# A change to a kernel

A Trainium2 kernel in Tile. Each change is traced through the code before it is run; then its result is given, and at the end why.

## The inputs

From the reference program:

~~~python
D_MODEL = 1024
BATCH = 1
SEQ = 256
DEPTH = 2
F32 = jnp.float32
PLE_DIM = 256
EPS = 1e-6
NEG = -1e30
TINY = 1e-30
SSD_W = D_MODEL
SSD_HEAD_DIM = 64
SSD_H = SSD_W // SSD_HEAD_DIM
SSD_G = 2
SSD_HG = SSD_H // SSD_G
SSD_N = 128
SSD_CONV = 5
SSD_XBC = SSD_W + 2 * SSD_G * SSD_N
SSD_CHUNK = 64
HG_W = D_MODEL
HG_HEAD_DIM = 128
HG_H = HG_W // HG_HEAD_DIM
HG_CHUNK = 16
ML_W = D_MODEL
ML_HEAD_DIM = 128
ML_H = ML_W // ML_HEAD_DIM
ML_CHUNK = 64
N_BRANCH = 3
D_FF = 2816
FFN_CONV = 3
IN_SIZES = (SSD_W, SSD_XBC, 2 * SSD_H,
            HG_W, 2 * HG_W, HG_W, HG_W,
            ML_W, ML_W, ML_W, 2 * ML_H, 2 * ML_H, ML_W,
            N_BRANCH * D_MODEL)
N_IN = sum(IN_SIZES)
DEPTH_2 = 1
MIX_WIDTH = D_MODEL
ATTN_WIDTH = MIX_WIDTH // 2
POOL_WIDTH = MIX_WIDTH - ATTN_WIDTH
N_DIFF_HEADS = 4
DIFF_HEAD_DIM = ATTN_WIDTH // (2 * N_DIFF_HEADS)
DIFF_VALUE_DIM = 2 * DIFF_HEAD_DIM
ROT_DIM = DIFF_HEAD_DIM // 4
ROPE_THETA = 500000.0
Q_BLOCK = 128
TOP_K_IN_GROUP = 2
def setup_inputs(seed=0):
    out = dict(first_inputs(seed))
    for name, value in second_inputs(seed + 1).items():
        if name != "x":
            out[name + "_2"] = value
    return out
def setup_inputs(seed=0):
    import zlib
    import numpy as np
    out = dict(_drawn_inputs(seed))
    spreads = {}
    factors = {'ssd_d': 6.849,
     'ssd_norm_g': 3.826,
     'hg_lb_raw': 5.278,
     'hg_norm_g': 6.539,
     'ml_i_bias': 8.0,
     'ml_norm_g': 7.413,
     'norm_ffn_g': 2.998,
     'ffn_conv_b': 3.005,
     'norm1_g_2': 8.0,
     'lambda_q1_2': 8.0,
     'lambda_k1_2': 8.0,
     'lambda_q2_2': 3.501,
     'lambda_k2_2': 8.0,
     'subln_g_2': 8.0,
     'pool_scale_2': 4.29,
     'norm2_g_2': 6.824,
     'b_router_group_2': 8.0,
     'b_router_expert_2': 8.0,
     'final_g_2': 2.957}
    for name, (base, spread) in spreads.items():
        noise = np.random.default_rng([zlib.crc32(name.encode()), seed]).standard_normal(out[name].shape)
        drawn = base * np.exp(spread * noise) if base else spread * noise
        out[name] = jnp.asarray(drawn.astype(out[name].dtype))
    for name, factor in factors.items():
        out[name] = (out[name] * factor).astype(out[name].dtype)
    return out
~~~

## The kernel

This version passes the check below. Parts that the changes do not touch are left out, as marked.

~~~python
import math
from contextlib import ExitStack
import numpy as np
import concourse.bass as bass
import concourse.tile as tile
from concourse import mybir
from concourse._compat import with_exitstack
F32 = mybir.dt.float32
F32R = mybir.dt.float32r
BF = mybir.dt.bfloat16
U8 = mybir.dt.uint8
AF = mybir.ActivationFunctionType
OP = mybir.AluOpType
D = 1024
S = 256
T = 256
NH = 16
DEPTH = 2
N_FF = 22
UB = 8
# ... lines 21 to 27 stand in the diff
EPS = 1e-6
TINY = 1e-30
BIG = 1e30
VEC_L = [("mix_g", 8), ("conv_w", 60), ("conv_b", 12), ("ssd_d", 8), ("ssd_g", 8), ("hg_g", 8), ("ml_g", 8),
         ("ffn_g", 8), ("fconv_w", 132), ("fconv_b", 44), ("sbias", 1), ("alog", 32)]
VEC_G = [("lb", 32), ("fin_g", 8), ("b_ada", 48), ("n1_g", 8), ("subln", 1), ("pscale", 4), ("n2_g", 8),
         ("out_g", 8), ("b_r", 36), ("lam", 4), ("c", 8)]
N_EXP = 32
CAP = 64
LAMBDA_INIT = 0.8 - 0.6 * math.exp(-0.3 * 0)
def raw_unit(e, u):
    return u in RAW_UNITS and e < N_EXP - 1
def offsets(spec):
    out, at = {}, 0
# ... lines 42 to 45 left out
VO, NV = offsets(VEC_L)
# ... lines 47 to 62 left out
def consts():
# ... lines 64 to 69 left out
    for h in (1, 2, 4, 8, 16, 32, 64):
        lv.append(((r // (2 * h)) == (c // (2 * h))) & ((r // h) != (c // h)))
    return np.ascontiguousarray(cm), np.ascontiguousarray(np.stack(lv, 1).astype(f))
def consts2():
# ... lines 74 to 88 left out
    for w in (2, 4, 8, 16):
        left = w // 2
        n = np.clip(at + w - left, 0, S) - np.clip(at - left, 0, S)
        rc.append(np.broadcast_to(1.0 / n[None, :], (128, S)))
# ... lines 93 to 96 left out
SPLITS = [("z", 1024), ("xbc", 1536), ("dt", 32), ("gq", 1024), ("gf", 2048), ("gi", 1024), ("gg", 1024),
          ("mq", 1024), ("mk", 1024), ("mv", 1024), ("mi", 16), ("mf", 16), ("mo", 1024), ("gate", 3072)]
WO, _ = offsets(SPLITS)
def layer_order():
    o = [("small",) if n == "small" else ("S", n, a * 128, (b - a) * 128) for n, a, b in XZ]
# ... lines 102 to 113 left out
def pack_layer(i, l):
# ... lines 115 to 122 left out
    units, small = [], None
    for e in layer_order():
        if e[0] == "S":
            units.append(_units(_blocks(part(*e[1:]))))
        elif e[0] == "M":
            units.append(_moving(part(*e[1:])))
        elif e[0] == "R":
            units.append(_units(_blocks(rest[e[1]])))
        else:
            s = np.concatenate([part("dt", 0, 32), part("mi", 0, 16), part("mf", 0, 16)], 1)
            small = s.reshape(8, 128, 64).transpose(1, 0, 2).reshape(128, 512)
    return np.concatenate(units, 0), np.ascontiguousarray(small)
R_UNITS = {"brs": 8, "brh": 8, "brm": 8, "wout": 8, "up": 44, "down": 22, "ple": 2, "pleg": 8}
def layout(i):
    f = np.float32
    out = {}
    out["xT"] = np.ascontiguousarray(i["x"][0].T.reshape(8, 128, S).transpose(1, 0, 2))
    out["pT"] = np.ascontiguousarray(i["p"][:, 0].transpose(0, 2, 1).reshape(DEPTH, 2, 128, S).transpose(0, 2, 1, 3))
    vecs = []
    for l in range(DEPTH):
        c = {}
        c["mix_g"] = _cols(i["norm_mix_g"][l])
# ... lines 145 to 157 left out
        vecs.append(np.concatenate([c[n] for n, _ in VEC_L], 1))
# ... lines 159 to 167 left out
    out["vecG"] = np.ascontiguousarray(np.concatenate([g[n] for n, _ in VEC_G], 1))
# ... lines 169 to 186 left out
class Stream:
    def __init__(self, nc, pool, plan, n_raw=5, n_hi=5, n_lo=4, ahead=2):
        self.nc, self.pool, self.plan = nc, pool, plan
        self.n_raw, self.n_hi, self.n_lo, self.ahead = n_raw, n_hi, n_lo, ahead
        self.loaded, self.begun, self.done, self.at = 0, 0, 0, 0
        self.raw, self.hi, self.pair = {}, {}, {}
        self.blk, self.pos = None, UB
        self.ring, self.slot, self.deep = set(), None, 0
    def load(self):
        i = self.loaded
        _, ap, w = self.plan[i]
        if len(self.ring) < self.n_raw:
            t = self.pool.tile([128, UW], F32, name="w_raw", bufs=self.n_raw)
            self.ring.add(i)
        else:
            t = self.slot()
        self.nc.sync.dma_start(t[:, :w], ap)
        self.raw[i] = t
        self.loaded += 1
    def begin(self):
        i = self.begun
        self.begun += 1
        if not self.plan[i][0].startswith("f"):
            w = self.plan[i][2]
            hi = self.hi[i] = self.pool.tile([128, UW], F32R, name="w_hi", bufs=self.n_hi)
            self.nc.scalar.copy(hi[:, :w], self.raw[i][:, :w])
    def end(self):
# ... lines 214 to 218 left out
        if i not in self.hi:
            self.pair[i] = raw
            return
        hi = self.hi.pop(i)
        lo = self.pool.tile([128, UW], F32R, name="w_lo", bufs=self.n_lo)
        self.nc.vector.tensor_sub(lo[:, :w], raw[:, :w], hi[:, :w].bitcast(F32))
        self.pair[i] = (hi, lo)
    def get(self, name, ahead=None):
        i = self.at
        ahead = self.ahead if ahead is None else ahead
# ... lines 229 to 231 left out
        while True:
            while self.loaded < min(n, self.done + self.n_raw + self.deep):
                self.load()
# ... lines 235 to 242 left out
    def fill(self):
        while self.loaded < self.n_raw:
            self.load()
        for _ in range(self.ahead + 1):
            self.begin()
            self.end()
    def block(self, name):
        if self.pos == UB:
            self.blk, self.pos = self.get(name), 0
        hi, lo = self.blk
        sl = slice(self.pos * 128, self.pos * 128 + 128)
        self.pos += 1
        return hi[:, sl], lo[:, sl]
class Multi:
    def __init__(self, net, n, dt=F32):
        self.t = [net.slot(dt) for _ in range((n + 3) // 4)]
    def ch(self, c, n=1):
        o = (c % 4) * T
        return self.t[c // 4][:, o:o + n * T]
class Net:
    def __init__(self, ctx, tc, aps, dbg=None):
        self.tc, self.nc, self.aps, self.dbg = tc, tc.nc, aps, dbg or {}
# ... lines 265 to 272 left out
        for l in range(DEPTH):
            u = 0
            for e in layer_order():
                if e[0] == "small":
                    plan.append((f"small{l}", aps[f"wsm{l}"], 512))
                    continue
                n = R_UNITS[e[1]] if e[0] == "R" else e[3] // 128
                for _ in range(n):
                    plan.append((f"{e[1]}{l}", aps[f"wl{l}"][u], UW))
                    u += 1
        for n, a, b in (("u2", 0, 4), ("v2", 4, 8), ("q2", 8, 16), ("o2", 16, 24)):
            plan += [(n, aps["win2"][u], UW) for u in range(a, b)]
        for e in range(N_EXP + 1):
            if e < N_EXP:
                plan += [(f"e{e}", aps["moe"][e, u], UW) for u in range(8)]
            if e:
                plan += [(f"{'f' if raw_unit(e - 1, u) else 'd'}{e - 1}", aps["moe"][e - 1, u], UW) for u in range(8, 12)]
        self.st = Stream(nc, self.wp, plan)
        self.bgs, self.later, self.par = [], [], []
        self.n_slots = 0
        self.hooks = (2, 6)
        self.st.slot = self.slot
# ... lines 295 to 298 left out
    def tmp(self, name, cols, dt=F32, bufs=2):
        return self.act.tile([128, cols], dt, name=name, bufs=bufs)
    def slot(self, dt=F32):
        self.n_slots += 1
        return self.sp.tile([128, SLOT], dt, name=f"s{self.n_slots}", tag="slot", bufs=N_SLOT)
    def dump(self, name, m):
        name += str(self.l)
        if name in self.dbg:
            if isinstance(m, tuple):
                return
            for c in range(8):
                src = m.ch(c) if isinstance(m, Multi) else m[:, c]
                self.nc.sync.dma_start(self.dbg[name][:, c], src)
    def defer(self, fn):
        self.later.append(fn)
    def chain(self, *fns):
        def run(k):
            fns[k]()
            if k + 1 < len(fns):
                self.defer(lambda: run(k + 1))
        run(0)
    def flush(self, once=False):
        while self.later:
            now, self.later = self.later, []
            for fn in now:
                fn()
            if once:
                break
    def tick(self):
        for g in list(self.bgs):
            try:
                if not next(g):
                    break
            except StopIteration:
                self.bgs.remove(g)
    def sequence(self, gens, n):
        for k in range(n):
            while len(gens) <= k:
                yield True
            yield from gens[k]
    def hook(self):
        self.flush(once=True)
        for g in list(self.par):
            try:
                next(g)
            except StopIteration:
                self.par.remove(g)
        self.tick()
    def drain(self, *gens):
        self.flush()
        while self.bgs and (not gens or any(g in self.bgs or g.gi_frame for g in gens)):
            self.tick()
# ... lines 351 to 353 left out
        t.matmul(out, whi, rlo, start=False, stop=False)
        t.matmul(out, wlo, rhi, start=False, stop=stop)
    def s_proj(self, name, n_oc, rhs, evac, nk=8, first=False, start=0):
        rhi, rlo = rhs
        for oc in range(start, n_oc, 2):
            ps = self.ps()
            if first and oc == 0:
                w = [self.st.get(name, ahead=2) for _ in range(2)]
                for kc in range(nk):
                    for j in range(2):
                        sl = slice(kc * 128, kc * 128 + 128)
                        t = self.nc.tensor
                        o = ps[:, j * T:(j + 1) * T]
                        k = dict(skip_group_check=True)
# ... lines 368 to 373 stand in the diff
                        hi, lo = self.st.block(name)
                        self.mm3(ps[:, j * T:(j + 1) * T], hi, lo, rhi.ch(kc), rlo.ch(kc), kc == 0, kc == nk - 1)
                        if self.st.pos in self.hooks:
                            self.hook()
            self.defer(lambda oc=oc, ps=ps: evac(oc, ps))
    def m_proj(self, name, lhs, evac):
        uhi, ulo = lhs
        ps = [self.ps(), self.ps()]
        for quarter in range(4):
            hi, lo = self.st.get(name)
            for k2 in range(2):
                kc = quarter * 2 + k2
                w = slice(k2 * 512, k2 * 512 + 512)
                for tt in range(2):
                    ts = slice(tt * 128, tt * 128 + 128)
                    t = self.nc.tensor
                    a, b = uhi.ch(kc)[:, ts], ulo.ch(kc)[:, ts]
                    t.matmul(ps[tt], a, hi[:, w], start=kc == 0, stop=False)
                    t.matmul(ps[tt], b, hi[:, w], start=False, stop=False)
                    t.matmul(ps[tt], a, lo[:, w], start=False, stop=kc == 7)
                    if tt == 0:
                        self.hook()
        self.defer(lambda: evac(ps))
    def split(self, src, hi, lo):
        self.nc.scalar.copy(hi, src)
        self.nc.vector.tensor_sub(lo, src, hi.bitcast(F32))
    def split_late(self, src, hi, lo):
        self.chain(lambda: self.nc.scalar.copy(hi, src), lambda: self.nc.vector.tensor_sub(lo, src, hi.bitcast(F32)))
# ... lines 402 to 426 stand in the diff
        lv = self.slot()
        nc.gpsimd.dma_start(lv[:, :896], aps["lvm"].rearrange("p a b -> p (a b)"))
        nc.vector.tensor_copy(self.lvm.rearrange("p a b -> p (a b)"), lv[:, :896])
        self.idb = cp.tile([128, 128], BF, name="idb")
        nc.vector.tensor_copy(self.idb, self.ident)
        self.big = cp.tile([128, 2, 128], BF, name="big")
        nc.vector.tensor_scalar(self.big, self.cm[:, 1:3], BIG, None, op0=OP.mult)
        self.pick = cp.tile([48, 16], F32R, name="pick")
        nc.vector.tensor_add(self.pick, self.ident[:48, 0:16], self.ident[:48, 32:48])
        a0 = self.vg[:, GO["lb"][0]:GO["lb"][0] + 16]
        a1 = self.vg[:, GO["lb"][0] + 16:GO["lb"][0] + 32]
        t = cp.tile([128, 6, 16], F32, name="lbt")
        nc.vector.tensor_max(t[:, 0], a0, a1)
        nc.vector.tensor_sub(t[:, 1], a0, t[:, 0])
# ... lines 441 to 451 left out
        nc.vector.tensor_scalar(self.lb1, self.lb, -1.0, 1.0, op0=OP.mult, op1=OP.add)
    def load_vec(self, l):
        self.vl[l] = self.cp.tile([128, NV], F32, name="vl", bufs=2)
        self.nc.scalar.dma_start(self.vl[l], self.aps["vecL"][l])
    def vec(self, name, k=0, n=1):
        o = VO[name][0] + k
        return self.vl[self.l][:, o:o + n]
    def sum_sq(self, ps, sq, first, last):
        def mm():
            for tt in range(2):
                self.nc.tensor.matmul(ps[:, tt:tt + 1], sq[:, tt * 128:tt * 128 + 128], self.one[:, 0:1],
                                      start=first and tt == 0, stop=last, skip_group_check=True)
        return lambda: self.nc.vector.tensor_add(sq[:, :T], sq[:, :T], sq[:, T:]), mm
    def rstd(self, r, ps, width):
        self.nc.scalar.activation(r, ps, AF.Sqrt, scale=1.0 / width, bias=self.eps)
        self.nc.vector.reciprocal(r, r)
    def wide(self, out, r):
        for tt in range(2):
            self.nc.tensor.matmul(out[:, tt * 128:tt * 128 + 128], r[:, tt:tt + 1].to_broadcast([128, 128]), self.ident,
                                  start=True, stop=True)
    def rms_start(self):
        self.hsum = self.bg()
    def rms_add(self, c, r=True):
        sq = self.tmp("sq", 2 * T)
        self.nc.scalar.activation(sq, self.h2c(c), AF.Square)
        ps = self.hsum[:, :2]
        def end():
            self.hr = self.bg()
            self.wide(self.hr, rt)
        if c == 6 and r:
            rt = self.tmp("rt", 4)[:, :2]
            self.defer(lambda: self.chain(*self.sum_sq(ps, sq, False, True), lambda: self.rstd(rt, ps, D), end))
        else:
# ... lines 485 to 493 stand in the diff
        late = []
        for c in range(8):
            u = self.tmp("u_f", T)
            nc.vector.scalar_tensor_tensor(u, self.h[:, c], g[:, c:c + 1], r, op0=OP.mult, op1=OP.mult)
            if late:
# ... lines 499 to 506 stand in the diff
                self.nc.scalar.copy(dst(oc), ps)
            else:
                self.nc.scalar.mul(dst(oc), ps, scale)
        return ev
# ... lines 511 to 533 stand in the diff
        for p in range(4):
            f, qg = self.slot(), self.slot()
            f3 = f[:, :1024].rearrange("p (d c) -> p d c", d=2)
            self.s_proj(f"gf{l}", 2, u, self.raw_to(lambda oc, f3=f3: f3[:, 1]))
            self.s_proj(f"gf{l}", 2, u, self.raw_to(lambda oc, f3=f3: f3[:, 0]))
            self.s_proj(f"gq{l}", 2, u, self.raw_to(lambda oc, qg=qg: qg[:, 0:512]))
            self.s_proj(f"gg{l}", 2, u, self.raw_to(lambda oc, qg=qg: qg[:, 512:1024]))
            if p % 2 == 0:
                v = self.slot()
                def ev(ps, v=v):
                    for tt in range(2):
                        nc.scalar.copy(v[:, tt * 512:tt * 512 + 512], ps[tt])
                self.m_proj(f"gi{l}", u, ev)
            self.flush()
            hgs.append(self.hgrn(p, f, qg, v, yh))
            if p == 0:
                hg = self.sequence(hgs, 7)
                self.bgs.append(hg)
        def gate():
            g = Multi(self, 8)
            self.s_proj(f"gate{l}", 8, u, self.raw_to(lambda c: g.ch(c, 2)))
            return g
        def branch(n, b, g, yy):
            self.flush()
            for k in range(2):
                nc.scalar.activation(g.t[k][:, :1024], g.t[k][:, :1024], AF.Sigmoid)
            def ev(oc, ps):
# ... lines 561 to 563 left out
                else:
                    t = self.tmp("x2b", 2 * T)
                    nc.vector.tensor_mul(t, ps, g.ch(oc, 2))
                    nc.vector.tensor_add(m, m, t)
                if n == 2:
                    self.defer(lambda: self.split_late(m, mm[0].ch(oc, 2), mm[1].ch(oc, 2)))
            self.s_proj(f"br{b}{l}", 8, yy, ev)
        def ml(hf):
            q, k, v, mo = (self.slot() for _ in range(4))
            self.s_proj(f"mq{l}", 4, u, self.raw_to(lambda c: q[:, c * T:c * T + 2 * T]))
            self.s_proj(f"mk{l}", 4, u, self.raw_to(lambda c: k[:, c * T:c * T + 2 * T], 128 ** -0.5))
            def ev(ps, v=v):
                for tt in range(2):
                    w = v[:, tt * 516:tt * 516 + 516].rearrange("p (a b) -> p a b", a=4)
                    nc.scalar.copy(w[:, :, 0:128], ps[tt].rearrange("p (a b) -> p a b", a=4))
                    nc.vector.memset(w[:, :, 128:129], 1.0)
            self.m_proj(f"mv{l}", u, ev)
            self.s_proj(f"mo{l}", 4, u, self.raw_to(lambda c: mo[:, c * T:c * T + 2 * T]))
            self.flush()
            hgs.append(self.mlstm(hf, q, k, v, mo, ym))
        g = gate()
        self.drain(ssd)
        yy = ys.pop()
        self.dump("y_ssd", yy)
        self.mg = Multi(self, 8)
        branch(0, "s", g, yy)
        ym = (Multi(self, 8, F32R), Multi(self, 8, F32R))
        hgs.append(self.ml_pre())
        self.hooks = H[1]
        ml(0)
        ml(1)
        self.hooks = H[2]
        g = gate()
        self.drain(*hgs[:4])
# ... lines 598 to 600 left out
        self.drain(hg)
        self.hooks = (2, 6)
        self.dump("y_ml", ym)
        mm = (Multi(self, 8, F32R), Multi(self, 8, F32R))
        branch(2, "m", g, ym)
        pp = (Multi(self, 2, F32R), Multi(self, 2, F32R))
        pt = self.slot()
        nc.scalar.dma_start(pt[:, :512].rearrange("p (a b) -> p a b", a=2), self.aps["pT"][l])
# ... lines 609 to 611 left out
        self.bgs.append(ada)
        def evo(oc, ps):
            self.add_h(oc, ps)
            self.defer(lambda: self.rms_add(oc))
        self.flush()
        self.s_proj(f"wout{l}", 8, mm, evo, first=True)
        ple = Multi(self, 8)
        self.bgs.remove(ada)
        self.hooks = (1, 3, 5, 7)
        self.s_proj(f"ple{l}", 8, pp, self.raw_to(lambda c: ple.ch(c, 2)), nk=2)
        self.hooks = (2, 6)
        self.flush()
        self.dump("hmix", self.h)
        u = self.norm(self.vec("ffn_g", 0, 8), self.h_rstd())
        fhi, flo = Multi(self, N_FF, F32R), Multi(self, N_FF, F32R)
        def conv3(oc, ps):
            i = oc // 2
            t = self.tmp("x2a", 2 * T, bufs=3)
            xs, ys = ([a[:, j * T:(j + 1) * T] for j in range(2)] for a in (ps, t))
            w = lambda j, k: self.vec("fconv_w", k * 2 * N_FF + j * N_FF + i)
            def mid():
                for j in range(2):
                    nc.scalar.activation(ys[j], xs[j], AF.Identity, scale=w(j, 1), bias=self.vec("fconv_b", j * N_FF + i))
            def sides():
                for j in range(2):
                    for k in (0, 2):
                        o = k - 1
                        a, b = max(0, -o), T - max(0, o)
                        nc.vector.scalar_tensor_tensor(ys[j][:, a:b], xs[j][:, a + o:b + o], w(j, k), ys[j][:, a:b],
                                                       op0=OP.mult, op1=OP.add)
            def act():
                nc.scalar.activation(ys[0], ys[0], AF.Silu)
            def gate():
                nc.vector.tensor_mul(ys[0], ys[0], ys[1])
            def parts():
                self.split_late(ys[0], fhi.ch(i), flo.ch(i))
            self.chain(mid, sides, act, gate, parts)
        self.s_proj(f"up{l}", 2 * N_FF, u, conv3, first=True)
        self.bgs.append(ada)
        self.flush()
        hh = (Multi(self, 8, F32R), Multi(self, 8, F32R))
        def evd(oc, ps):
            self.add_h(oc, ps)
            self.defer(lambda: self.split_late(self.h2c(oc), hh[0].ch(oc, 2), hh[1].ch(oc, 2)))
        self.s_proj(f"down{l}", 8, (fhi, flo), evd, nk=N_FF)
        self.flush()
# ... lines 658 to 664 stand in the diff
            t = self.tmp("x2b", 2 * T)
# ... lines 666 to 675 stand in the diff
        sq = self.tmp("sq", 2 * T)
        for j in range(2):
            self.nc.scalar.activation(sq[:, j * T:(j + 1) * T], self.h[:, c + j], AF.Square, scale=self.gv("fin_g", c + j))
        ps = self.hsum2[:, :2]
        self.defer(lambda: self.chain(*self.sum_sq(ps, sq, c == 0, c == 6)))
    def h_rstd(self):
        self.flush()
        return self.hr[:, :T]
    def add_h(self, oc, ps):
        self.nc.vector.tensor_add(self.h2c(oc), self.h2c(oc), ps)
    def conv5(self, oc, ps):
        nc = self.nc
        w = lambda c, k: self.vec("conv_w", k * 12 + c)
        def mid():
            for j in range(2):
                nc.scalar.activation(self.xbc.ch(oc + j), ps[:, j * T:(j + 1) * T], AF.Identity, scale=w(oc + j, 2),
                                     bias=self.vec("conv_b", oc + j))
        def sides():
            for j in range(2):
                x, y = ps[:, j * T:(j + 1) * T], self.xbc.ch(oc + j)
                for k in (0, 1, 3, 4):
                    o = k - 2
                    a, b = max(0, -o), T - max(0, o)
                    nc.vector.scalar_tensor_tensor(y[:, a:b], x[:, a + o:b + o], w(oc + j, k), y[:, a:b],
# ... lines 700 to 705 stand in the diff
        hi, lo = self.st.get(f"small{l}")
        ps = self.ps()
        for kc in range(8):
            w = slice(kc * 64, kc * 64 + 64)
            self.mm3(ps[:64, :T], hi[:, w], lo[:, w], u[0].ch(kc), u[1].ch(kc), kc == 0, kc == 7)
        self.bgs.append(self.small_post(ps))
    def small_post(self, ps):
        nc = self.nc
        sm = self.tmp("u_f", T)
        nc.scalar.activation(sm[:64], ps[:64, :T], AF.Identity, bias=self.vec("sbias")[:64])
        yield
        pt = self.bg()
        for tt in range(2):
            nc.tensor.transpose(pt[:, tt * 64:tt * 64 + 64], sm[:64, tt * 128:tt * 128 + 128], self.ident[:64, :64])
# ... lines 720 to 722 left out
        wb = self.slot()
        ab, e, z, z2, p, lp = (wb[:, k * 128:k * 128 + 128].rearrange("p (a b) -> p a b", a=2) for k in range(6))
        nc.vector.scalar_tensor_tensor(ab, raw, -1.0, raw, op0=OP.mult, op1=OP.max)
        nc.scalar.activation(e, ab, AF.Exp, scale=-1.0)
        a = self.tmp("a_exp", 32, bufs=1)
        nc.scalar.activation(a, self.vec("alog", 0, 32), AF.Exp)
        nc.vector.tensor_scalar(z, e, 2.0, None, op0=OP.add)
# ... lines 730 to 733 left out
        for k in (15, 13, 11, 9, 7, 5, 3):
            nc.vector.scalar_tensor_tensor(p, p, 1.0 / k, z2, op0=OP.add, op1=OP.mult)
        nc.vector.scalar_tensor_tensor(lp, p, 1.0, z, op0=OP.add, op1=OP.mult)
        nc.vector.tensor_scalar(lp, lp, 2.0, None, op0=OP.mult)
        self.dt = self.act.tile([128, 2, 32], F32, name="dt")
        nc.vector.scalar_tensor_tensor(self.dt, raw[:, :, 0:32], 0.0, lp[:, :, 0:32], op0=OP.max, op1=OP.add)
        self.lf = self.act.tile([128, 2, 16], F32, name="lf")
        nc.vector.scalar_tensor_tensor(self.lf, raw[:, :, 48:64], 0.0, lp[:, :, 48:64], op0=OP.min, op1=OP.subtract)
# ... lines 742 to 750 left out
    def ssd(self, z, ys):
        nc = self.nc
        xbc, la, dt = self.xbc, self.la, self.dt
        cbs = self.slot()
        cb = [cbs[:, g * 512:g * 512 + 512].rearrange("p (a b) -> p a b", a=2) for g in range(2)]
        def cb_mm(g):
            ps = self.bg()
            for j in range(2):
                nc.tensor.matmul(ps[:, j * T:j * T + T], xbc.ch(8 + g)[:, j * 128:j * 128 + 128], xbc.ch(10 + g),
                                 start=True, stop=True)
            return ps
        def cb_out(g, ps):
            nc.scalar.copy(cbs[:, g * 512:g * 512 + 512], ps)
        xt = [self.slot(), self.slot()]
        def xt_mm(c4, tt):
            ps = self.bg()
            for c in range(4):
                nc.tensor.transpose(ps[:, c * 128:c * 128 + 128], xbc.ch(c4 * 4 + c)[:, tt * 128:tt * 128 + 128],
# ... lines 769 to 771 left out
        for c4 in range(2):
            for tt in range(2):
                if pend:
                    nc.scalar.copy(pend[0], pend[1])
                pend = (xt[tt][:, c4 * 512:c4 * 512 + 512], xt_mm(c4, tt))
                yield
        nc.scalar.copy(pend[0], pend[1])
        ps = cb_mm(0)
        yield
        cb_out(0, ps)
        ps = cb_mm(1)
# ... lines 783 to 785 left out
        ps, pb = self.bg(), self.bg()
# ... lines 787 to 799 left out
        def exponents(h):
            PO[h] = []
            for d in range(2):
                p = self.bg()
                self.spread(p, row, 48, h, d)
                PO[h].append(p)
        def exps(h):
            po = PO.pop(h)
            e = self.tmp("x3", 768).rearrange("p (a b) -> p a b", a=2)
            for d in range(2):
                k = 16 * d + h
                nc.scalar.activation(e[:, d, :256], po[d][:, :256], AF.Exp, scale=-1.0, bias=nb[:, d, k:k + 1])
                nc.scalar.activation(e[:, d, 256:], po[d][:, 256:384], AF.Exp, scale=-1.0, bias=nb[:, 1 - d, k:k + 1])
            E[h] = e
        def weights(h):
            g, e = h // 8, E.pop(h)
            at = self.tmp("x2b", 512).rearrange("p (a b) -> p a b", a=2)
            ab = self.tmp("u_f", 256).rearrange("p (a b) -> p a b", a=2)
            st = nc.vector.scalar_tensor_tensor
            for j in range(2):
                dg = slice(j * 128, j * 128 + 128)
                near, far = (dt[:, j, 16 * d + h:16 * d + h + 1] for d in (j, 1 - j))
                st(at[:, j], e[:, j, :256], near, cb[g][:, j], op0=OP.mult, op1=OP.mult)
                st(ab[:, j], e[:, 1 - j, 256:], far, cb[g][:, j, dg], op0=OP.mult, op1=OP.mult)
# ... lines 824 to 833 left out
        def gated(c):
            py = PY.pop(c)
            y = xbc.ch(c)
            nc.vector.scalar_tensor_tensor(y, y, self.vec("ssd_d", c), py[:, :T], op0=OP.mult, op1=OP.add)
# ... lines 838 to 850 left out
        out = Multi(self, 8, F32R), Multi(self, 8, F32R)
        ys.append(out)
        ps = self.bg()
        for c in range(0, 8, 2):
            sq = self.tmp("sq", 2 * T)
            nc.scalar.activation(sq, xbc.ch(c, 2), AF.Square)
            yield True
            add, mm = self.sum_sq(ps[:, (c // 4) * 2:(c // 4) * 2 + 2], sq, c == 0, c % 4 == 2)
            add()
# ... lines 860 to 868 left out
        for g in range(2):
            r = pr[:, g * T:g * T + T]
            yield True
            for c in range(4 * g, 4 * g + 4):
                y = xbc.ch(c)
                nc.vector.scalar_tensor_tensor(y, y, self.vec("ssd_g", c), r, op0=OP.mult, op1=OP.mult)
                if c % 2:
                    x, hi, lo = xbc.ch(c - 1, 2), out[0].ch(c - 1, 2), out[1].ch(c - 1, 2)
                    nc.scalar.copy(hi, x)
                    yield True
                    nc.vector.tensor_sub(lo, x, hi.bitcast(F32))
        yield
    def rows(self, src, k):
        nc = self.nc
        row = self.slot(F32R)[:k, :768].rearrange("p (a b) -> p a b", a=2)
        nc.scalar.copy(row[:, :, :T], src[:k])
# ... lines 885 to 889 left out
    def spread(self, p, row, k, h, d):
        t = self.nc.tensor
        t.matmul(p[:, :384], self.pick[:k, h:h + 1].to_broadcast([k, 128]), row[:, d], start=True, stop=True)
        t.matmul(p[:, d * 128:d * 128 + 128], self.idb, self.big[:, d], start=False, stop=True, skip_group_check=True)
        t.matmul(p[:, 256:384], self.idb, self.big[:, d], start=False, stop=True, skip_group_check=True)
    def hgrn(self, p, f, qg, v, out):
# ... lines 896 to 898 left out
        kk = self.slot()
        k4 = kk[:, :1024].rearrange("p (d c t) -> p d c t", d=2, c=2)
        for d in range(2):
            nc.scalar.activation(kk[:, d * 512:d * 512 + 512], f[:, (1 - d) * 512:(1 - d) * 512 + 512], AF.Sigmoid,
                                 scale=-1.0)
            yield
        nc.scalar.activation(f[:, :1024], f[:, :1024], AF.Sigmoid)
        yield
        nc.scalar.activation(qg[:, :1024], qg[:, :1024], AF.Silu)
        yield
        for d in range(2):
            for c in range(2):
                k = d * 8 + p * 2 + c
                b, b1 = self.lb[:, l, k:k + 1], self.lb1[:, l, k:k + 1]
                nc.vector.tensor_scalar(f4[:, 1 - d, c], f4[:, 1 - d, c], b1, b, op0=OP.mult, op1=OP.add)
# ... lines 914 to 916 left out
        qq = self.slot()
        kcs, att = self.slot(), qg
        nc.vector.tensor_add(kcs[:, 0:512], kk[:, 0:512], kk[:, 512:1024])
        yield
        nc.vector.tensor_mul(qq[:, :1024].rearrange("p (d c) -> p d c", d=2), q[:, None, :].to_broadcast([128, 2, 512]),
# ... lines 922 to 933 left out
        kc = kcs[:, 512:1024]
        nc.scalar.copy(kc.rearrange("p (n a h) -> p n a h", a=2, h=1), ap(ka, 0, [[2, T], [513, 2], [1, 1]]))
# ... lines 936 to 940 left out
        while h < 128:
# ... lines 942 to 944 left out
            mul = nc.vector.tensor_mul
            pos = [[512 + h, 2], [2 * h, n], [1, h]]
            x = ap(ka, 0, pos)
            mul(x, x, ap(fa, 512 + h, [[-(512 + h), 2], [2 * h, n], [0, h]]))
            h2 = 2 * h
            if h < 64:
                kc = kcs[:, 512 * (lev % 2):512 * (lev % 2) + 512]
                nc.scalar.copy(kc.rearrange("p (n a h) -> p n a h", a=2, h=h2),
                               ap(ka, 0, [[2 * h2, n // 2], [512 + h2, 2], [1, h2]]))
            x = ap(qa, 0, pos)
            mul(x, x, ap(fa, h, [[512 - h, 2], [2 * h, n], [0, h]]))
            if h < 64:
                x = ap(fa, 0, [[2 * h, 2 * n], [1, 1]])
                mul(x, x, ap(fa, h, [[2 * h, 2 * n], [1, 1]]))
            if lev == 0:
                nc.vector.tensor_mul(a3, pd, self.ident[:, None, :].to_broadcast([128, 4, 128]))
            nc.vector.copy_predicated(a3, self.lvm[:, lev][:, None, :].to_broadcast([128, 4, 128]), ps)
# ... lines 962 to 965 left out
        ps = self.bg()
# ... lines 967 to 972 left out
        nc.scalar.copy(off, ps)
# ... lines 974 to 989 left out
        rs = self.tmp("g_rs", 4)
        nc.scalar.activation(rs, ss, AF.Sqrt, scale=1.0 / 128, bias=self.eps)
        nc.vector.reciprocal(rs, rs)
        on = kcs[:, 0:512]
        for k in range(4):
            nc.vector.tensor_scalar(on[:, k * 128:k * 128 + 128], po[:, k * 128:k * 128 + 128], rs[:, k:k + 1], None,
# ... lines 996 to 1000 left out
    def finish(self, on, g, gate, out, k0):
        nc = self.nc
        ps = self.bg()
# ... lines 1004 to 1008 left out
        for c in range(2):
            nc.vector.scalar_tensor_tensor(y[:, c * T:c * T + T], ps[:, c * T:c * T + T], self.vec(g, k0 + c), gate(c),
                                           op0=OP.mult, op1=OP.mult)
        nc.scalar.copy(out[0].ch(k0, 2), y)
        yield
        nc.vector.tensor_sub(out[1].ch(k0, 2), y, out[0].ch(k0, 2).bitcast(F32))
    def ml_pre(self):
        nc, lf, ig = self.nc, self.lf, self.ig
        ps = self.bg()
# ... lines 1018 to 1036 left out
        ps = self.bg()
# ... lines 1038 to 1041 left out
        w = self.slot()
# ... lines 1043 to 1050 left out
        ps = self.bg()
# ... lines 1052 to 1058 left out
        nc.scalar.activation(en, en, AF.Exp, scale=-1.0)
        self.ml_en = en
        yield
    def mlstm(self, hf, q, k, v, mo, out):
        nc = self.nc
        st = self.slot()
        st4 = st[:, :1024].rearrange("p (t c n) -> p t c n", t=2, c=4)
        mv = self.tmp("ml_mv", 16).rearrange("p (a b c) -> p a b c", a=2, b=4)
        P, W, N = {}, {}, {}
        nc.scalar.activation(mo[:, :1024], mo[:, :1024], AF.Sigmoid)
        yield
        def scores(c):
# ... lines 1071 to 1076 left out
            for d in range(2):
                p = self.bg()
                self.spread(p, self.ml_m, 40, h, d)
                pm.append(p)
            P[c] = pq, pm
        def weights(c):
# ... lines 1083 to 1086 left out
            for d in range(2):
# ... lines 1088 to 1091 left out
                nc.scalar.activation(e[:, :256], pm[d][:, :256], AF.Exp, scale=-1.0, bias=self.ml_a[:, d, hc:hc + 1])
                nc.scalar.activation(e[:, 256:384], pm[d][:, 256:384], AF.Exp, scale=-1.0,
# ... lines 1094 to 1096 left out
                sc.append(w)
            W[c] = sc
        def values(c):
# ... lines 1100 to 1102 left out
            for tt in range(2):
# ... lines 1104 to 1111 left out
                pn.append(p)
            N[c] = pn
        def heads(c):
# ... lines 1115 to 1124 left out
            for tt in range(2):
                y = st4[:, tt, c]
                nc.vector.tensor_scalar(y, pn[tt][:, 0:128], den[:, tt, 0:1], None, op0=OP.mult)
                nc.vector.scalar_tensor_tensor(y, pn[tt][:, 129:257], den[:, tt, 1:2], y, op0=OP.mult, op1=OP.add)
# ... lines 1129 to 1142 left out
        rs = self.tmp("ml_rs", 8).rearrange("p (a b) -> p a b", a=2)
        nc.scalar.activation(rs, mv[:, :, :, 1], AF.Sqrt, bias=self.eps)
        yield
        nc.vector.reciprocal(rs, rs)
        def norm(c2):
            for c in range(2 * c2, 2 * c2 + 2):
                for tt in range(2):
                    nc.vector.tensor_scalar(st4[:, tt, c], st4[:, tt, c], mv[:, tt, c, 0:1], rs[:, tt, c:c + 1],
                                            op0=OP.subtract, op1=OP.mult)
        norm(0)
        yield
        yield True
        norm(1)
# ... lines 1156 to 1162 left out
    def ada(self, g0, g1):
        nc, cp = self.nc, self.cp
        if g0 == 0:
            self.sc = cp.tile([128, 8], F32, name="ada_c")
            nc.scalar.activation(self.sc, self.gv("c", 0, 8), AF.Silu)
            self.mod = cp.tile([128, 48], F32, name="ada_mod")
        sc, mod = self.sc, self.mod
        def load(k):
            w = self.slot()[:, :UW]
            nc.scalar.dma_start(w, self.aps["wada"][k])
            return w
        nxt = load(g0 * 8)
        for g in range(g0, g1):
            acc = self.slot()[:, :UW]
            for kc in range(8):
                w = nxt
                if g * 8 + kc < g1 * 8 - 1:
                    nxt = load(g * 8 + kc + 1)
                if kc == 0:
                    nc.vector.tensor_scalar(acc, w, sc[:, 0:1], None, op0=OP.mult)
                else:
                    nc.vector.scalar_tensor_tensor(acc, w, sc[:, kc:kc + 1], acc, op0=OP.mult, op1=OP.add)
# ... lines 1185 to 1193 left out
    def before2(self):
        nc, cp = self.nc, self.cp
        cmt, rct, wpt = self.slot(), self.slot(), self.slot()
        nc.scalar.dma_start(cmt[:, :640], self.aps["cm2"][:, 0:640])
        nc.scalar.dma_start(rct[:, :1024], self.aps["cm2"][:, 640:1664])
        nc.scalar.dma_start(wpt[:, :512], self.aps["wp2"].rearrange("p a b -> p (a b)"))
# ... lines 1200 to 1202 left out
        nc.scalar.dma_start(iot, self.aps["cm2"][:, 1664:1856])
        self.io64, self.earlier = iot[:, 0:128], iot[:, 128:192].rearrange("p (a b) -> p a b", a=8)
        self.wr = cp.tile([128, 8, 36], F32, name="wr2")
        nc.scalar.dma_start(self.wr, self.aps["wr2"])
        yield
        self.gs1 = cp.tile([128, 8], F32, name="gs1")
        nc.vector.scalar_tensor_tensor(self.gs1, self.mod[:, 8:16], 1.0, self.gv("n1_g", 0, 8), op0=OP.add, op1=OP.mult)
# ... lines 1210 to 1217 left out
        ps = self.bg()
# ... lines 1219 to 1223 left out
        nc.vector.tensor_scalar(nlam, nlam, LAMBDA_INIT, None, op0=OP.subtract)
        yield
    def before_moe(self):
        nc, wr = self.nc, self.wr
        gs = self.gs2 = self.cp.tile([128, 8], F32, name="gs2")
        nc.vector.scalar_tensor_tensor(gs, self.mod[:, 32:40], 1.0, self.gv("n2_g", 0, 8), op0=OP.add, op1=OP.mult)
# ... lines 1230 to 1232 left out
        ps = self.bg()
        for kc in range(8):
            nc.tensor.matmul(ps[:, :36], self.mod[:, 24 + kc:25 + kc].to_broadcast([128, 128]), wr[:, kc],
# ... lines 1236 to 1239 left out
        nc.vector.tensor_mul(wr, wr, gs[:, :, None].to_broadcast([128, 8, 36]))
        self.shb = self.slot()
        for c4 in range(2):
            ps = self.bg()
            for c in range(4):
                k = 24 + c4 * 4 + c
                nc.tensor.matmul(ps[:, c * 128:c * 128 + 128], self.mod[:, k:k + 1].to_broadcast([128, 128]), self.ident,
                                 start=True, stop=True)
            yield
            nc.scalar.copy(self.shb[:, c4 * 512:c4 * 512 + 512], ps)
            yield
    def shifted(self, u, k, hi, lo):
        b = self.mod[:, k:k + 1]
        self.nc.scalar.activation(hi, u, AF.Identity, bias=b)
        self.nc.vector.scalar_tensor_tensor(lo, u, b, hi.bitcast(F32), op0=OP.add, op1=OP.subtract)
    def block2(self):
        nc = self.nc
        self.l = 0
        self.flush()
# ... lines 1259 to 1265 left out
        ps = self.bg()
# ... lines 1267 to 1269 left out
        u = Multi(self, 8, F32R), Multi(self, 8, F32R)
# ... lines 1271 to 1274 left out
        up = [self.slot(), self.slot()]
# ... lines 1276 to 1278 left out
        def evu(oc, ps):
            nc.scalar.copy(up3[oc // 2][:, :, 8:8 + T], ps.rearrange("p (a b) -> p a b", a=2))
        self.s_proj("u2", 4, u, evu, first=True)
        self.flush()
# ... lines 1283 to 1288 left out
        self.bgs.append(first_out())
        v = self.slot()
        def ev(ps):
            for tt in range(2):
                nc.scalar.copy(v[:, tt * 512:tt * 512 + 512], ps[tt])
# ... lines 1294 to 1300 left out
        st = self.slot()
# ... lines 1302 to 1306 left out
        self.st.deep = DEEP
        hg, sqs = Multi(self, 8), []
# ... lines 1309 to 1344 left out
    def attention(self, hd, qk, v, at, mm):
# ... lines 1346 to 1348 left out
        ps = self.bg()
        nc.tensor.matmul(ps, self.pm, x, start=True, stop=True)
        yield
        two = lambda a: a.rearrange("p (a b) -> p a b", a=2)
# ... lines 1353 to 1385 left out
        ps = self.bg()
# ... lines 1387 to 1392 left out
        ps = self.bg()
# ... lines 1394 to 1398 left out
        st, ss, rs = at["st"], at["ss"], at["rs"]
# ... lines 1400 to 1425 left out
    def pool(self, up, mm):
# ... lines 1427 to 1434 left out
        for g, w in enumerate((2, 4, 8, 16)):
            x = up(g)
            a, lo, hi = x, 0, n
            width, k = 1, 0
            buf = self.slot()
            while width < w:
# ... lines 1441 to 1446 left out
                else:
                    lo, hi = lo + d, hi - d
# ... lines 1449 to 1475 left out
    def moe(self, sqs, hg):
# ... lines 1477 to 1514 left out
        two = act.tile([128, 2, 8], F32, name="r_two")
# ... lines 1516 to 1519 left out
        ps = self.bg()
# ... lines 1521 to 1608 left out
        def gu_unit(e, k, u):
# ... lines 1610 to 1613 left out
            hi, lo = self.st.get(f"e{e}", ahead=2)
# ... lines 1615 to 1641 left out
        def d_unit(e, n, u):
# ... lines 1643 to 1647 left out
            parts = self.st.get(f"{'f' if raw else 'd'}{e}", ahead=2)
            for k2 in range(2):
                kc = u * 2 + k2
                w = slice(k2 * 512, k2 * 512 + 512)
                first, last = kc == 0, kc == 3
# ... lines 1653 to 1677 left out
        first = prep(0)
# ... lines 1679 to 1724 left out
        self.drain()
        hg, ps = Multi(self, 8), self.ps()
# ... lines 1727 to 1732 left out
    def overflow(self, xhi, xlo, after):
# ... lines 1734 to 1744 left out
        st = s2[:, :2 * T].rearrange("p (a b) -> p a b", a=2)
        t = nc.tensor
        with tc.If(cnt > CAP):
            with tc.For_i(0, N_EXP) as e:
                def load(k, w):
                    for u in range(4):
                        src = self.aps["moe"][bass.ds(e, 1), 4 * k + u].rearrange("o p c -> p (o c)")
                        nc.sync.dma_start(w[u][:, :UW], src)
# ... lines 1753 to 1801 left out
    def end_sums(self, hg, ps, accs=None):
# ... lines 1803 to 1834 left out
def kernel_body(ctx: ExitStack, tc: tile.TileContext, aps, out, dbg=None):
# ... lines 1836 to 1841 left out
    b.drain()
    b.block2()
def kernel(**inputs):
# ... lines 1845 to 1847 left out
    arrays, aps = {}, {}
    for name, a in layout({k: np.asarray(v) for k, v in inputs.items()}).items():
        arrays[f"in_{name}"] = a
        aps[name] = nc.dram_tensor(f"in_{name}", a.shape, mybir.dt.from_np(a.dtype), kind="ExternalInput").ap()
# ... lines 1852 to 1856 left out
~~~

## The check

Each version is built for the chip and then run in the instruction-level simulator with its race detector on. The run must end, and the outputs must be finite and agree with the reference within bounds. A version can fail by a data race, a semaphore race, a deadlock, NaN or inf, wrong values, a read of memory that it has not written, or a refusal by the build. The simulator fills memory that was never written with NaN and refuses most reads of bytes that still belong to an earlier tile. Tile gives a tile its slot at its first write; tiles of one tag take their slots in the order in which the code first writes them, while other ready work may be reordered; a deadlock over slots is found when the kernel is built.

## Change 1, to the kernel above

~~~diff
--- before.py
+++ after.py
@@ -21,7 +21,7 @@
 SLOT = 1032
 N_SLOT = 26
 DEEP, DEEP2 = 13, 8
-XZ = ("xbc", 0, 4), ("z", 0, 2), ("xbc", 4, 8), ("z", 2, 4), ("xbc", 8, 12), ("z", 4, 6), ("small", 0, 0), ("z", 6, 8)
+XZ = ("z", 0, 4), ("xbc", 0, 8), ("z", 4, 6), ("xbc", 8, 12), ("small", 0, 0), ("z", 6, 8)
 RAW_UNITS = (11,)
 H = (2, 6), (2, 5, 7), (2, 5, 7)
 UW = UB * 128
@@ -368,6 +368,8 @@
                         t.matmul(o, w[j][0][:, sl], rhi.ch(kc), start=kc == 0 and j == 0, stop=False, **k)
                         t.matmul(o, w[j][0][:, sl], rlo.ch(kc), start=False, stop=False, **k)
                         t.matmul(o, w[j][1][:, sl], rhi.ch(kc), start=False, stop=kc == nk - 1, **k)
+                    if first > 1 and kc % 2:
+                        self.hook()
             else:
                 for j in range(2):
                     for kc in range(nk):
@@ -402,25 +404,31 @@
     def setup(self):
         nc, aps, cp = self.nc, self.aps, self.cp
         self.h = self.act.tile([128, 8, T], F32, name="h")
+        self.vl = {}
+        self.load_vec(0)
         for c in range(0, 8, 2):
-            (nc.sync if c < 4 else nc.scalar).dma_start(self.h[:, c:c + 2], aps["xT"][:, c:c + 2])
+            (nc.sync if c == 4 else nc.scalar).dma_start(self.h[:, c:c + 2], aps["xT"][:, c:c + 2])
+            if c == 0:
+                self.st.load()
+                self.st.load()
         self.eps = cp.tile([128, 1], F32, name="eps")
         nc.vector.memset(self.eps, EPS)
         self.one = cp.tile([128, 128], F32, name="one")
         nc.vector.memset(self.one, 1.0)
         self.rms_start()
+        self.raw_start()
+        for c in range(0, 8, 2):
+            self.raw_add(0, c)
+            if c == 0:
+                self.st.fill()
         for c in range(0, 8, 2):
             self.rms_add(c)
-        self.vl = {}
-        self.load_vec(0)
         self.cm = cp.tile([128, 6, 128], F32, name="cm")
         nc.gpsimd.dma_start(self.cm, aps["cm"].rearrange("p (a b) -> p a b", a=6))
         self.ident, self.ls, self.lg, self.up_, self.dn_, self.ones = (self.cm[:, k] for k in range(6))
         self.vg = cp.tile([128, NG], F32, name="vg")
         nc.gpsimd.dma_start(self.vg, aps["vecG"])
-        self.flush()
-        self.st.fill()
-        self.first = self.h_rstd()
+        self.flush(once=True)
     def setup2(self):
         nc, aps, cp = self.nc, self.aps, self.cp
         self.lvm = cp.tile([128, 7, 128], U8, name="lvm")
@@ -485,9 +493,24 @@
             self.defer(lambda: self.chain(*self.sum_sq(ps, sq, c == 0, c == 6)))
     def h2c(self, c):
         return self.h[:, c:c + 2].rearrange("p a b -> p (a b)")
-    def norm(self, g, r):
+    def raw_start(self):
+        self.hg = Multi(self, 8, F32R), Multi(self, 8, F32R)
+    def raw_add(self, l, c):
+        o = VO["mix_g"][0]
+        for k in (c, c + 1):
+            g, hi = self.vl[l][:, o + k:o + k + 1], self.hg[0].ch(k)
+            self.nc.scalar.mul(hi, self.h[:, k], g)
+            self.nc.vector.scalar_tensor_tensor(self.hg[1].ch(k), self.h[:, k], g, hi.bitcast(F32),
+                                                op0=OP.mult, op1=OP.subtract)
+    def norm(self, g, r, u=None):
+        if u is None:
+            u = Multi(self, 8, F32R), Multi(self, 8, F32R)
+        for _ in self.norm_steps(g, r, u):
+            pass
+        return u
+    def norm_steps(self, g, r, u):
         nc = self.nc
-        hi, lo = Multi(self, 8, F32R), Multi(self, 8, F32R)
+        hi, lo = u
         def lower():
             lo_, u_, hi_ = late.pop(0)
             nc.vector.tensor_sub(lo_, u_, hi_.bitcast(F32))
@@ -499,8 +522,9 @@
                 lower()
             nc.scalar.copy(hi.ch(c), u)
             late.append((lo.ch(c), u, hi.ch(c)))
+            yield
         lower()
-        return hi, lo
+        yield
     def raw_to(self, dst, scale=None):
         def ev(oc, ps):
             if scale is None:
@@ -511,23 +535,43 @@
     def layer(self, l):
         nc = self.nc
         self.l = l
-        u = self.norm(self.vec("mix_g", 0, 8), self.h_rstd() if l else self.first)
+        u = Multi(self, 8, F32R), Multi(self, 8, F32R)
+        rs = self.slot()[:, :T]
+        self.xbc = Multi(self, 12)
+        z = Multi(self, 8)
+        def evz(oc, ps):
+            if oc < n_raw:
+                t = self.tmp("x2b", 2 * T)
+                two = lambda x: x.rearrange("p (a b) -> p a b", a=2)
+                def scale():
+                    nc.vector.tensor_mul(two(t), two(ps), rs[:, None, :].to_broadcast([128, 2, T]))
+                self.chain(scale, lambda: nc.scalar.activation(z.ch(oc, 2), t, AF.Silu))
+            else:
+                nc.scalar.activation(z.ch(oc, 2), ps, AF.Silu)
+        ys = []
+        ssd = self.scan = self.ssd(z, ys)
+        n_raw = XZ[0][2]
+        held = []
+        self.s_proj(f"z{l}", 2, self.hg, lambda *a: held.append(a), first=2)
+        self.h_rstd()
+        nc.scalar.copy(rs, self.hr[:, :T])
+        self.defer(lambda: evz(*held[0]))
+        norm = self.norm_steps(self.vec("mix_g", 0, 8), rs, u)
+        self.par.append(norm)
+        self.hooks = (1, 3, 5, 7)
+        self.s_proj(f"z{l}", n_raw, self.hg, evz, start=2)
+        self.hooks = (2, 6)
+        for _ in norm:
+            pass
         if l == 0:
             self.setup2()
         if l + 1 < DEPTH:
             self.load_vec(l + 1)
-        self.xbc = Multi(self, 12)
-        z = Multi(self, 8)
-        def evz(oc, ps):
-            nc.scalar.activation(z.ch(oc, 2), ps, AF.Silu)
-        ys = []
-        ssd = self.ssd(z, ys)
-        for n, a, b in XZ:
+        for n, a, b in XZ[1:]:
             if n == "small":
                 self.small(l, u)
-                self.bgs.append(ssd)
             else:
-                self.s_proj(f"{n}{l}", b, u, self.conv5 if n == "xbc" else evz, first=n == "xbc" and a == 0, start=a)
+                self.s_proj(f"{n}{l}", b, u, self.conv5 if n == "xbc" else evz, start=a)
         yh, ym = (Multi(self, 8, F32R), Multi(self, 8, F32R)), None
         hgs = []
         self.hooks = H[0]
@@ -658,7 +702,9 @@
         self.dump("hffn", self.h)
         self.rms_start()
         last = l == DEPTH - 1
-        if last:
+        if not last:
+            self.raw_start()
+        else:
             self.hsum2 = self.bg()
             self.bgs.insert(0, self.before2())
         def evg(oc, ps):
@@ -666,10 +712,21 @@
             def add():
                 nc.vector.tensor_mul(t, t, ple.ch(oc, 2))
                 nc.vector.tensor_add(self.h2c(oc), self.h2c(oc), t)
-            self.chain(lambda: nc.scalar.activation(t, ps, AF.Sigmoid), add,
-                       lambda: self.last_add(oc) if last else self.rms_add(oc))
+            def parts():
+                if last:
+                    self.last_add(oc)
+                else:
+                    self.raw_add(l + 1, oc)
+                    self.rms_add(oc)
+            self.chain(lambda: nc.scalar.activation(t, ps, AF.Sigmoid), add, parts)
         self.s_proj(f"pleg{l}", 8, hh, evg, first=True)
-        self.drain()
+        if last:
+            self.drain()
+        else:
+            while self.bgs:
+                self.tick()
+            for _ in range(3):
+                self.flush(once=True)
         self.dump("h_end", self.h)
     def last_add(self, c):
         self.rms_add(c, False)
@@ -700,6 +757,8 @@
                                                    op0=OP.mult, op1=OP.add)
         def act():
             nc.scalar.activation(self.xbc.ch(oc, 2), self.xbc.ch(oc, 2), AF.Silu)
+            if oc == 10:
+                self.bgs.append(self.scan)
         self.chain(mid, sides, act)
     def small(self, l, u):
         nc = self.nc
~~~

### Trace

1. The diff, hunk by hunk.
 - `XZ` is reordered: z 0-4, xbc 0-8, z 4-6, xbc 8-12, small, z 6-8. This sets the weight plan and the packing.
 - `s_proj` gains a hook on odd `kc` when `first > 1`.
 - `setup` loads `vl[0]` first, issues two weight loads early, adds `raw_start`/`raw_add` (four slots in F32R), calls `fill` inside the loop, and flushes once only.
 - `norm` becomes a generator, `norm_steps`, with a wrapper.
 - `layer` runs z 0-4 on unnormalised `self.hg`, scales by `rs` in `evz`, and steps the norm from `self.par`.
 - The end of `layer` adds `raw_add(l + 1, oc)` and replaces `drain` by ticks and three flushes.
 - `conv5` appends `self.scan` at `oc == 10`.

2. Does the weight order still match? `layer_order` builds its "S" entries from `XZ`, and both `pack_layer` and the plan walk that list. z 0-4 gives 512 // 128 = 4 units. `layer` takes two through `s_proj(..., 2, ..., first=2)` (oc 0) and two through `start=2` up to `n_raw = 4` (oc 2). `XZ[1:]` then takes 8 xbc, 2 z, 4 xbc, small, 2 z. Totals are 8 z and 12 xbc. With `nk=8` every unit is used up, so `pos == UB` at each new name. The orders agree.

3. Does `fill` tolerate the early loads? `load` advances `loaded` from 0 to 2, and `fill` continues `while self.loaded < self.n_raw`, so loads 2, 3 and 4 follow. Then come three begin/end pairs, as before. The five loads put indices 0..4 into the ring, one tile each.

4. Who writes what `raw_add` reads? In `setup`, `load_vec(0)` and the four `h` loads precede it. `hi` is written by `scalar.mul(hi, h, g)`; `lo` is then h·g − hi on the Vector engine, with `hi` read as F32. All operands are SBUF, and `g` is a [128, 1] column; the Trainium skill says an ACTIVATE takes a per-partition scale. For layer 1, `load_vec(1)` was issued inside layer 0, so `vl[1]` exists.

5. Are four `sq` tiles over two buffers a deadlock, now that `setup` only flushes once? The third square waits for the release of the first, whose last reader is `mm`, issued at the first hook of the z projection. The instructions traced in between are z matmuls on `hg`, weight splits and loads; none reads a later `sq`. The add and `mm` of c = 0 need only the first `sq`, `self.one` and `hsum`. No cycle forms, because the add and `mm` of c = 0 do not wait for the third square.

6. Does the statistic finish before use in layer 0? After the one flush, each chain has done its add. Hook kc = 1 runs the four `mm` in the order 0, 2, 4, 6; hook 3 runs `rstd`; hook 5 runs `end`, which writes `self.hr`. `h_rstd` then flushes the rest, including the deferred `held.append`. So `held[0]` exists before `evz(*held[0])` is run, and `hr` is written before `scalar.copy(rs, ...)`.

7. The layer boundary. After the last `pleg` group, evg(6) is deferred. Flush 1 runs the sigmoid, flush 2 runs `add`, flush 3 runs `parts`, which calls `raw_add(1, 6)` and `rms_add(6)`. So `hg` channels 6 and 7 are traced before layer 1's first matmul. Could oc 4 lag? Its chain began four hooks earlier. The remaining add, mm, rstd and end of c = 6 need four passes; z 0 gives hooks at kc 1, 3, 5, 7, and `h_rstd` flushes anyway. The tick loop before the flushes empties `bgs`, in which the printed lines put only `ada`.

8. Is the z algebra right? `wide` puts r[t] in every partition at column t. The projection sums over channels, so W·(h·g·r) = r[t]·(W·(h·g)). `scale` multiplies the two 256-column halves of `ps` by `rs[:, None, :]` broadcast, one PSUM input and one SBUF input, which meets the Trainium skill's PSUM rule of at most one tensor from PSUM for VectorE. Silu follows into `z.ch`. oc 4 and 6 fail `oc < n_raw` and use the normalised `u`. `n_raw` is bound before any `evz` runs.

9. `norm_steps` yields 8 + 1 times. The `start=2` projection gives 2 × 4 = 8 hooks, so one lower remains and `for _ in norm: pass` finishes it. The exhausted generator stays in `self.par` until the next hook, where `StopIteration` removes it. `late` holds one entry when the next `u_f` is written, two tiles in two buffers. `u` is complete in program order before the xbc projection.

10. Does the scan start too early? oc 10's evacuation is deferred at the end of xbc 8-12. `small` has no hook and appends `small_post`. z 6-8 has four hooks: mid, sides, then `act`, which appends `self.scan` behind `small_post`. `tick` breaks on a falsy yield, so the scan first runs after `small_post` ends or yields true; its `self.dt` and `self.la` reads stand as in the old order, `small_post` first. xbc channels 0 to 11 have their Silu by then. The sequence `hg` is appended later, at p == 0, after the flush. `drain(ssd)` ends with `ssd` finished.

11. Slots at the start of a layer: hg 4, u 4, rs 1, xbc 3, z 2, lv 1 = 15, plus at layer 1 hh 4 and ple 2 whose readers are already traced: 21 of 26. During `pleg`, hh 4, ple 2 and hg 4 make 10, plus the few of `ada`; the 12 of fhi/flo have had their last reader traced in `down`. Program order never needs a slot from a later instruction.

12. PSUM. `held[0]` keeps one `ps` tile while oc 2 takes another; `m_proj` already holds two at once. `hsum` and `hr` from `bg` coexist as before. The pool counts are in left-out lines, but the printed demand does not exceed that of other phases. The `first` group puts its start flag only at kc 0, j 0, and the hooks write other PSUM tiles, so no flag touches its bank.

13. Weighing: the riskiest new access is layer 1's read of `hg` channels 6 and 7 after a partial flush, closed by `for _ in range(3): self.flush(once=True)` matching the three-step evg chain exactly. The scan start is closed by the placement of `small` before any hook. No fault emerged; the forecast is that the version passes, with residual doubt over left-out pool sizes.

Verdict before the run: it passes the check (chance of passing: 86 in 100).

### Result

The version passed the check.

## Why change 1 passed

A near version read memory that it had not written, or went out of bounds:

~~~text
RuntimeError: Attempt to read data for sbuf tensor s9_147 (id: 36) accessed memory that's uninitialized
~~~

From that version to this one:

~~~diff
--- before.py
+++ after.py
@@ -552,7 +552,9 @@
         ssd = self.scan = self.ssd(z, ys)
         n_raw = XZ[0][2]
-        self.s_proj(f"z{l}", 2, self.hg, evz, first=2)
+        held = []
+        self.s_proj(f"z{l}", 2, self.hg, lambda *a: held.append(a), first=2)
         self.h_rstd()
         nc.scalar.copy(rs, self.hr[:, :T])
+        self.defer(lambda: evz(*held[0]))
         norm = self.norm_steps(self.vec("mix_g", 0, 8), rs, u)
         self.par.append(norm)
~~~

The easiest break is the first z group. It runs on the unnormalised `self.hg`, so its `evz` must multiply by `rs`, which is written only after the statistic arrives. `s_proj` ends by deferring `evac(oc, ps)`, and `self.h_rstd()` calls `self.flush()`, which runs every deferred step until `later` is empty.

In the near version that deferred step was `evz` itself. Inside `h_rstd` it issued `scale`, which reads `rs[:, None, :]`, before `nc.scalar.copy(rs, self.hr[:, :T])` was issued. Nothing had written the slot, so the read found uninitialised memory.

The slot names support this. In layer 0 `self.hg` takes s1 to s4, `u` takes s5 to s8, and `rs = self.slot()[:, :T]` is next, s9. The message names `s9_147`; that the reader is `scale` is likely, since the message does not name the instruction.

In this version the flush runs only `held.append(a)`. The copy is issued next, and `self.defer(lambda: evz(*held[0]))` queues the evacuation after it, to run at the first hook of the `start=2` projection. The deciding rule, from the code and the message, is that a read issued before any write has no writer to wait for.

On a chip. No chip run of this version is shown, and a pass in the simulator leaves that open.

The trace in hindsight. Step 6 comes nearest: it sees `held.append` flushed and `hr` written before the copy, but says only that `held[0]` exists before `evz`, not that `rs` is written before `scale` reads it. Step 13 names another access as riskiest.

Step 5, "none reads a later `sq`", is false: `flush(once=True)` in `setup` issues all four `add()`s, so those of c = 4 and c = 6 read the third and fourth `sq` before the first `mm`. The result shows no deadlock there.

Step 11, "21 of 26", is false for layer 1: `lv` belongs to `setup2`, under `if l == 0`, so the listed slots are 15 at layer 0 and 20 at layer 1.

Step 12's pool sizes and step 10's scan reads rest partly on left-out lines; the pass settles both for the build and simulator.

To carry over. When a projection's evacuation is deferred and needs a value computed after it, check that no full flush between the projection and the write of that value can issue the evacuation first.
